# A change to a kernel

A Trainium2 kernel in Tile for eight cores. Each change is traced through the code before it is run; then its result is given, and at the end why.

## The inputs

From the reference program:

~~~python
D_MODEL = 1024
BATCH = 1
SEQ = 2048
DEPTH = 1
CHUNK = 64
MEM_LEN = 256
EPS = 1e-6
NEG = -1e30
FOX_HEAD_DIM = 64
D_FOX = 3 * D_MODEL // 4
FOX_HEADS = D_FOX // FOX_HEAD_DIM
Q_BLOCK = 128
D_S5 = 3 * D_MODEL // 4
S5_GROUP = 16
S5_GROUPS = D_S5 // S5_GROUP
S5_STATE = 64
D_MEM = D_MODEL // 2
MEM_HEADS = 4
MEM_HEAD_DIM = D_MEM // MEM_HEADS
N_BRANCH = 3
IN_SIZES = (D_FOX, D_FOX, D_FOX, FOX_HEADS, D_FOX,
            D_S5, D_S5,
            D_MEM, D_MEM,
            N_BRANCH * D_MODEL)
N_IN = sum(IN_SIZES)
kernel_name = "hybrid_fox_s5_memory_gated_block"
~~~

The reference program's inputs, by name, type and shape, before any split over the cores:

~~~text
x: bfloat16 [1, 2048, 1024]
mem: bfloat16 [1, 256, 1024]
g_norm: bfloat16 [1, 1024]
g_mem_norm: bfloat16 [1, 1024]
g_final: bfloat16 [1024]
w_in: bfloat16 [1, 1024, 8716]
b_forget: bfloat16 [1, 12]
b_merge: bfloat16 [1, 3072]
w_mem_kv: bfloat16 [1, 1024, 1024]
lam_re: bfloat16 [1, 48, 64]
lam_im: bfloat16 [1, 48, 64]
log_step: bfloat16 [1, 48]
s5_b_re: bfloat16 [1, 48, 64, 16]
s5_b_im: bfloat16 [1, 48, 64, 16]
s5_c_re: bfloat16 [1, 48, 16, 64]
s5_c_im: bfloat16 [1, 48, 16, 64]
s5_d: bfloat16 [1, 768]
w_glu: bfloat16 [1, 768, 768]
b_glu: bfloat16 [1, 768]
w_proj_fox: bfloat16 [1, 768, 1024]
w_proj_s5: bfloat16 [1, 768, 1024]
w_proj_mem: bfloat16 [1, 512, 1024]
w_out: bfloat16 [1, 1024, 1024]
~~~

## The kernel

This version passes the check below. Parts that the changes do not touch are left out, as marked.

~~~python
import contextlib
import numpy as np
import ml_dtypes
import concourse.bass as bass
from concourse import mybir
from concourse.libnrt import PhysicalAddress, get_dma_mask_from_physical, logical_to_physical_core_id
from concourse.kernels.custom_comms.mesh import tile_mesh_einops_device
AX = ("core_a", "core_b", "hbm")
BF = mybir.dt.bfloat16
FP = mybir.dt.float32
HF = mybir.dt.float16
ACT = mybir.ActivationFunctionType
OP = mybir.AluOpType
GROUPS = [list(range(8))]
D = 1024
EPS = 1e-6
NEG = -1e30
MAGIC = 12582912.0
TWO_PI = 6.2831850
O_Q, O_K, O_V, O_FL, O_GF, O_U, O_GS, O_QM, O_GM, O_GL = (
    0, 768, 1536, 2304, 2316, 3084, 3852, 4620, 5132, 5644)
def input_shard_spec():
    return {
        "w_mem_kv": (None, None, AX),
    }
# ... lines 26 to 59 left out
    return dict(ident=np.eye(128).astype(bf), tf=tf, tb=tb.astype(bf))
def kernel(tc, ins, outs):
    nc = tc.nc
    T = _tables()
# ... lines 64 to 66 left out
    V, S, G, PE, SY = nc.vector, nc.scalar, nc.gpsimd, nc.tensor, nc.sync
# ... lines 68 to 74 left out
    ET = mybir.EngineType
    with contextlib.ExitStack() as es, tc.manual_schedule(engines={ET.Activation}):
        cst = es.enter_context(tc.sbuf_pool(name="cst", bufs=1))
        tmp = es.enter_context(tc.sbuf_pool(name="tmp", bufs=2, side="right"))
        hp = es.enter_context(tc.sbuf_pool(name="hp", bufs=1, side="right"))
        wst = tc.alloc_tile_pool(name="wst", bufs=1, side="right")
        s5p = tc.alloc_tile_pool(name="s5p", bufs=1, side="right")
        psa = tc.alloc_tile_pool(name="psa", bufs=2, space=bass.MemoryType.PSUM)
        psb = []
        def ps_a():
            if psb:
                return psb[0].tile([128, 512], FP, name="pb", tag="a", bufs=6)
            return psa.tile([128, 512], FP, name="pa", tag="a", bufs=2)
        def ps_s():
            return psa.tile([128, 1024], FP, name="pss", tag="s", bufs=2)
        def ps_y():
            if psb:
                return psb[0].tile([128, 512], FP, name="pyb", tag="y", bufs=2)
            return psa.tile([128, 512], FP, name="py", tag="y", bufs=2)
        S.preload_act_table_set("natural_log_exp_and_others")
        xown = wst.tile([128, 2, D], BF, name="xown", tag="mx")
# ... lines 96 to 98 left out
        vecs = cst.tile([64, 128], BF, name="vecs")
        V.memset(vecs[:], 0.0)
        ident = cst.tile([128, 128], BF, name="ident")
        S.dma_start(out=ident[:], in_=dr["ident"][:, :])
        S.dma_start(out=vecs[0:8], in_=ins["g_norm"][0].rearrange("(m p) -> m p", p=128))
        S.dma_start(out=vecs[8:16], in_=ins["g_mem_norm"][0].rearrange("(m p) -> m p", p=128))
        S.dma_start(out=vecs[16:40], in_=ins["b_merge"][0].rearrange("(m p) -> m p", p=128))
        S.dma_start(out=vecs[40:46], in_=ins["b_glu"][0].rearrange("(m p) -> m p", p=128))
        tf = cst.tile([128, 407], FP, name="tf")
        S.dma_start(out=tf[:], in_=dr["tf"][bass.ds(pida, 1)].rearrange("o p f -> (o p) f"))
        kk, s_pm, s_mp, ic = tf[:, 0:17], tf[:, 17:18], tf[:, 18:19], tf[:, 19:275]
        tri, par = tf[:, 275:403], tf[:, 403:407]
        sp = tc.alloc_tile_pool(name="sp", bufs=1)
        def mine(ap):
            n = len(ap.shape)
            a = ap[bass.ds(pidg, 1)]
            return a.rearrange("o a b -> (o a) b") if n == 3 else a.rearrange("o a b c -> (o a) b c")
        lamn = sp.tile([18, 128], BF, name="lamn")
        SD = G.dma_start
# ... lines 118 to 123 left out
        lst = sp.tile([128, 6], BF, name="lst")
        SD(out=lst[:], in_=ins["log_step"][:, :].rearrange("o (g r) -> r o g", r=8)[bass.ds(pidg, 1)].rearrange("q o g -> (q o) g").to_broadcast([128, 6]))
        B1 = sp.tile([128, 6, 16], BF, name="B1")
        B2 = sp.tile([128, 6, 16], BF, name="B2")
# ... lines 128 to 133 left out
        cn = sp.tile([96, 128], BF, name="cn")
# ... lines 135 to 138 left out
        ident16 = cst.tile([128, 128], HF, name="ident16")
        V.tensor_copy(ident16[:], ident[:])
        identf = cst.tile([128, 128], FP, name="identf")
        V.tensor_copy(identf[:], ident[:])
        warm = cst.tile([128, 512], BF, name="warm")
        V.memset(warm[:], 0.0)
        def warm_up(n):
            for _ in range(n):
                p = ps_y()
                PE.matmul(p[:], warm[:, 0:128], warm[:], start=True, stop=True)
        warm_up(12)
        def load_w(c0, n, name):
            w = wst.tile([128, 8, 512], BF, name=name, tag="w", bufs=4)
            SY.dma_start(out=w[:, :, 0:n], in_=w_in[:, c0:c0 + n].rearrange("(k p) n -> p k n", p=128))
            return w
        CH = [("f", 0, 512), ("f", 512, 256)] + [("g", 512 * i, min(512, 4864 - 512 * i)) for i in range(10)]
        def load_chunk(i):
            b, o, n = CH[i]
            return load_w((O_GF if b == "f" else O_GS) + o, n, "wg%d" % i)
        wch = {i: load_chunk(i) for i in range(4)}
        memx = wst.tile([128, 2, D], BF, name="memx", tag="mx")
        SY.dma_start(out=memx[:], in_=ins["mem"][0].rearrange("(h p) d -> p h d", p=128))
        wkv = wst.tile([128, 8, 128], BF, name="wkv", tag="wkv", bufs=1)
        SY.dma_start(out=wkv[:], in_=ins["w_mem_kv"][0].rearrange("(k p) n -> p k n", p=128))
        def dyn(off, n):
            return w_in[:, bass.ds(off, n)].rearrange("(k p) n -> p k n", p=128)
        vecT = cst.tile([128, 46], FP, name="vecT")
        pt = psa.tile([128, 64], BF, name="ptv", tag="a", bufs=2)
# ... lines 167 to 169 left out
        lpar = cst.tile([128, 2], FP, name="lpar")
        V.tensor_scalar(lpar[:], par[:, 2:4], -1.0, 1.0e4, OP.add, OP.mult)
        epsc = cst.tile([128, 1], FP, name="epsc")
        V.memset(epsc[:], EPS)
        def rstd(ss, name):
            ms = tmp.tile([128, 1], FP, name="ms", tag="ms" + name)
            S.activation(ms[:], ss, ACT.Ln, bias=epsc[:], scale=1.0 / D)
            rs = tmp.tile([128, 1], FP, name="rs", tag="rs" + name)
            S.activation(rs[:], ms[:], ACT.Exp, scale=-0.5)
            return rs
        def norm_a(src, nm):
            sss = []
            for hh in range(2):
                ss = tmp.tile([128, 1], FP, name="ss", tag="ss" + nm)
                if hh == 0:
                    sq = tmp.tile([128, D], BF, name="sq", tag="sq", bufs=1)
                    S.activation(sq[:], src[:, hh, :], ACT.Square, accum_out=ss[:])
                else:
                    xn1 = tmp.tile([128, D], HF, name="xn", tag="xn")
# ... lines 189 to 191 left out
            for hh in range(2):
                rs = rstd(sss[hh][:], nm)
                xn = tmp.tile([128, D], HF, name="xn", tag="xn")
# ... lines 195 to 197 left out
        def norm_b(xs_, gcol, dst):
            pts = []
            for hh in range(2):
                pt = psa.tile([128, 8, 128], HF, name="ptx", tag="a", bufs=2)
                for k in range(8):
                    PE.transpose(pt[:, k, :], xs_[hh][:, k * 128:(k + 1) * 128], ident16[:])
                V.tensor_tensor(dst[:, 0:5, hh * 128:(hh + 1) * 128], pt[:, 0:5],
                                gcol[:, 0:5].unsqueeze(2).to_broadcast([128, 5, 128]), OP.mult)
                for k in range(5, 8):
                    S.activation(dst[:, k, hh * 128:(hh + 1) * 128], pt[:, k], ACT.Copy, scale=gcol[:, k:k + 1])
        start = contextlib.ExitStack()
        start.enter_context(tc.manual_schedule(engines={ET.DVE, ET.PE}))
        hown = wst.tile([128, 8, 256], HF, name="hown")
        norm_b(norm_a(xown, "x"), gnT, hown)
        warm_up(3)
        sgf = cst.tile([128, 8, 256], BF, name="sgf")
        sgs = cst.tile([128, 6, 256], BF, name="sgs")
        sgm = cst.tile([128, 4, 256], BF, name="sgm")
        qmT = cst.tile([128, 4, 256], HF, name="qmT")
        sgl = cst.tile([128, 24, 256], BF, name="sgl")
        def flat(ap):
            return ap.rearrange("p a b -> p (a b)")
# ... lines 220 to 245 left out
        gp = {}
        def gates(i):
            gates_mm(i)
            gates_ev(i)
        def gates_ev(i):
            b, o, n = CH[i]
            ev_tiles(b, o // 128, gp.pop(i), n // 128)
        def gates_mm(i):
            w = wch.pop(i)
            b, o, n = CH[i]
            p = gp[i] = ps_s()
            for j in range(n // 128):
                for k in range(8):
                    PE.matmul(p[:, j * 256:(j + 1) * 256], w[:, k, j * 128:(j + 1) * 128], hown[:, k, :],
                              start=(k == 0), stop=(k == 7))
        hall = hp.tile([128, 8, 8, 256], HF, name="hall", tag="hall")
# ... lines 262 to 264 left out
        pt = psa.tile([128, 18], BF, name="ptl", tag="a", bufs=2)
        PE.transpose(pt[:], lamn[:], ident[0:18, 0:18])
        lam = sp.tile([128, 18], FP, name="lam")
        V.tensor_copy(lam[:], pt[:])
        lr, li = lam[:, 0:6], lam[:, 6:12]
        dsk6 = cst.tile([128, 6], FP, name="dsk6")
        V.tensor_copy(dsk6[:], lam[:, 12:18])
        B2f = sp.tile([128, 6, 16], FP, name="B2f")
        V.tensor_scalar(B2f[:], B2[:], s_mp, None, OP.mult)
        S.preload_act_table_set("natural_log_exp_and_others")
        step = sp.tile([128, 6], FP, name="step")
        S.activation(step[:], lst[:], ACT.Exp)
        lrs = sp.tile([128, 6], FP, name="lrs")
        V.tensor_tensor(lrs[:], lr, step[:], OP.mult)
        magk = sp.tile([128, 6, 17], FP, name="magk")
        def b17(ap):
            return ap.unsqueeze(2).to_broadcast([128, 6, 17])
# ... lines 282 to 285 left out
        r0 = sp.tile([128, 6], FP, name="r0")
        t0 = sp.tile([128, 6], FP, name="t0")
        V.tensor_tensor(t0[:], li, step[:], OP.mult)
        y0 = sp.tile([128, 6], FP, name="y0")
        V.tensor_scalar(y0[:], t0[:], float(1.0 / (2 * np.pi)), None, OP.mult)
        def frac(y, shape, nm, pool):
            t = pool.tile(shape, FP, name="frt" + nm, tag="frt" + nm)
            V.tensor_scalar(t[:], y, MAGIC, None, OP.add)
            r = pool.tile(shape, FP, name="frr" + nm, tag="frr" + nm)
            V.scalar_tensor_tensor(r[:], t[:], MAGIC, y, OP.subtract, OP.subtract)
            return r
        nr0 = frac(y0[:], [128, 6], "a", sp)
        V.tensor_scalar(r0[:], nr0[:], 0.5, -0.5, OP.min, OP.max)
        V.tensor_scalar(r0[:], r0[:], -1.0, None, OP.mult)
        yk = sp.tile([128, 6, 17], FP, name="yk")
        V.tensor_tensor(yk[:], b17(r0[:]), kkb, OP.mult)
        rk = frac(yk[:], [128, 6, 17], "b", sp)
        y8 = sp.tile([128, 6], FP, name="y8")
        V.tensor_scalar(y8[:], r0[:], 8.0, None, OP.mult)
        r8 = frac(y8[:], [128, 6], "c", sp)
        cosT = s5p.tile([128, 6, 256], FP, name="cosT")
        sinT = s5p.tile([128, 6, 256], FP, name="sinT")
        for g in range(6):
            V.tensor_scalar(cosT[:, g, :], ic, r8[:, g:g + 1], -1.0, OP.mult, OP.mult)
        V.tensor_scalar(sinT[:], cosT[:], MAGIC, None, OP.add)
        rc = sp.tile([128, 6, 256], FP, name="rc")
        V.scalar_tensor_tensor(rc[:], sinT[:], MAGIC, cosT[:], OP.subtract, OP.subtract)
        def trig(r, shape, cos_t, sin_t):
            S.activation(sin_t, r, ACT.Sin, scale=-TWO_PI)
            S.activation(cos_t, r, ACT.Sin, scale=TWO_PI / 2)
            V.tensor_tensor(cos_t, cos_t, cos_t, OP.mult)
            V.tensor_scalar(cos_t, cos_t, -2.0, 1.0, OP.mult, OP.add)
        ck = sp.tile([128, 6, 17], FP, name="ck")
        sk = sp.tile([128, 6, 17], FP, name="sk")
        start.close()
        for i in range(2, 5):
            gates(i)
            wch[i + 4] = load_chunk(i + 4)
        wqkv = wst.tile([128, 8, 384], BF, name="wqkv")
        wu = wst.tile([128, 8, 99], BF, name="wu")
# ... lines 326 to 332 left out
        bfo = cst.tile([128, 3], BF, name="bfo")
        SY.dma_start(out=bfo[:], in_=ins["b_forget"][:, bass.ds(half_ * 3, 3)].to_broadcast([128, 3]))
        tb = cst.tile([128, 768], BF, name="tb")
# ... lines 336 to 338 left out
        gates_mm(5)
        trig(rk[:], None, ck[:], sk[:])
        trig(rc[:], None, cosT[:], sinT[:])
        Ar, Ai = ck, sk
        V.tensor_tensor(Ar[:], ck[:], magk[:], OP.mult)
        V.tensor_tensor(Ai[:], sk[:], magk[:], OP.mult)
        rho = cst.tile([128, 6], FP, name="rho")
        V.tensor_copy(rho[:], magk[:, :, 8])
        nre = sp.tile([128, 6], FP, name="nre")
        V.tensor_scalar(nre[:], Ar[:, :, 1], -1.0, None, OP.add)
        nim = Ai[:, :, 1]
        den = sp.tile([128, 6], FP, name="den")
        d2 = sp.tile([128, 6], FP, name="d2")
        V.tensor_tensor(den[:], lr, lr, OP.mult)
        V.tensor_tensor(d2[:], li, li, OP.mult)
        V.tensor_tensor(den[:], den[:], d2[:], OP.add)
        rden = sp.tile([128, 6], FP, name="rden")
        V.reciprocal(rden[:], den[:])
        fr = sp.tile([128, 6], FP, name="fr")
        fi = sp.tile([128, 6], FP, name="fi")
        fa = sp.tile([128, 6], FP, name="fa")
        V.tensor_tensor(fr[:], nre[:], lr, OP.mult)
        V.tensor_tensor(fa[:], nim, li, OP.mult)
        V.tensor_tensor(fr[:], fr[:], fa[:], OP.add)
        V.tensor_tensor(fr[:], fr[:], rden[:], OP.mult)
        V.tensor_tensor(fi[:], nim, lr, OP.mult)
# ... lines 365 to 367 left out
        def cmul(dst, a, p, b, q, op, shape, nm):
            t = sp.tile(shape, FP, name="cm" + nm, tag="cm" + nm)
            u = sp.tile(shape, FP, name="cn" + nm, tag="cn" + nm)
            V.tensor_tensor(t[:], a, p, OP.mult)
            G.tensor_tensor(u[:], b, q, OP.mult)
            V.tensor_tensor(dst, t[:], u[:], op)
# ... lines 374 to 376 left out
        Bb1 = sp.tile(s3, FP, name="Bb1")
        Bb2 = sp.tile(s3, FP, name="Bb2")
        cmul(Bb1[:], frb, B1[:], fib, B2f[:], OP.add, s3, "x")
        cmul(Bb2[:], frb, B2f[:], fib, B1[:], OP.subtract, s3, "x")
        Bb1h = sp.tile(s3, BF, name="Bb1h")
        V.tensor_copy(Bb1h[:], Bb1[:])
        def ab(tab, lo, n):
            return tab[:, :, lo:lo + n].unsqueeze(3).to_broadcast([128, 6, n, 16])
        def hbc(m, n):
            return m[:].unsqueeze(2).to_broadcast([128, 6, n, 16])
        memT = wst.tile([128, 8, 256], HF, name="memT", tag="memT", bufs=1)
        norm_b(mx_, gmT, memT)
        kvp = ps_a()
        for k in range(8):
            PE.matmul(kvp[:, 0:256], wkv[:, k, :], memT[:, k, :], start=(k == 0), stop=(k == 7))
        kvown = cst.tile([128, 256], HF, name="kvown")
        S.copy(kvown[:], kvp[:, 0:256])
        kvall = wst.tile([128, 8, 256], HF, name="kvall", tag="mx")
        tile_mesh_einops_device(tc, kvall[:], kvown[:], repeat="R p f -> S p R f", replica_groups=GROUPS)
        gates_ev(5)
        wch[9] = load_chunk(9)
        gates(6)
        wch[10] = load_chunk(10)
        gates(7)
        pt = psa.tile([128, 2, 96], BF, name="ptc", tag="a", bufs=2)
        PE.transpose(pt[:, 0, :], cn[:], ident[0:96, 0:96])
        PE.transpose(pt[0:64, 1, :], cn[:, 64:128], ident[0:96, 0:96])
        PE.transpose(pt[64:128, 1, :], cn[:, 0:64], ident[0:96, 0:96])
        C1 = sp.tile([128, 6, 16], FP, name="C1")
        C2 = sp.tile([128, 6, 16], FP, name="C2")
        V.tensor_scalar(C1[:].rearrange("p g h -> p (g h)"), pt[:, 0, :], s_pm, None, OP.mult)
        V.tensor_scalar(C2[:].rearrange("p g h -> p (g h)"), pt[:, 1, :], -1.0, None, OP.mult)
        EB = sp.tile([128, 6, 8, 16], BF, name="EB")
        CA = s5p.tile([128, 6, 9, 16], BF, name="CA")
        CJ = s5p.tile([128, 6, 8, 16], BF, name="CJ")
        s8, s9 = [128, 8, 16], [128, 9, 16]
        for g in range(6):
            def gb(tab, lo, n):
                return tab[:, g, lo:lo + n].unsqueeze(2).to_broadcast([128, n, 16])
            def hh_(m, n):
                return m[:, g, :].unsqueeze(1).to_broadcast([128, n, 16])
            cmul(EB[:, g], gb(Ar, 9, 8), hh_(Bb1, 8), gb(Ai, 9, 8), hh_(Bb2, 8), OP.add, s8, "e")
            cmul(CA[:, g], gb(Ar, 0, 9), hh_(C1, 9), gb(Ai, 0, 9), hh_(C2, 9), OP.add, s9, "c")
            cmul(CJ[:, g], gb(Ar, 1, 8), hh_(C2, 8), gb(Ai, 1, 8), hh_(C1, 8), OP.subtract, s8, "e")
        wch[11] = load_chunk(11)
        tile_mesh_einops_device(tc, hall[:].rearrange("p t k c -> p t (k c)"),
                                hown[:].rearrange("p k c -> p (k c)"),
                                repeat="R p f -> S p R f", replica_groups=GROUPS)
        gates(8)
        gates(9)
        E1 = s5p.tile([128, 6, 128], BF, name="E1")
        EJ = s5p.tile([128, 6, 128], BF, name="EJ")
        Gm = sp.tile([16, 6, 8, 16], BF, name="Gm")
        TP = s5p.tile([128, 6, 8, 16], BF, name="TP")
        G.memset(TP[:], 0.0)
        for g in range(6):
            pt = psa.tile([128, 128], BF, name="pte", tag="a", bufs=2)
            PE.transpose(pt[:], EB[:, g].rearrange("p t h -> p (t h)"), ident[:])
            V.tensor_copy(E1[:, g, :], pt[:])
            V.tensor_copy(EJ[:, g, 0:64], pt[:, 64:128])
            V.tensor_scalar(EJ[:, g, 64:128], pt[:, 0:64], -1.0, None, OP.mult)
            pg = ps_a()
            PE.matmul(pg[0:16, 0:128], Bb1h[:, g, :], CA[:, g, 0:8, :], start=True, stop=True)
            V.tensor_copy(Gm[:, g].rearrange("p k h -> p (k h)"), pg[0:16, 0:128])
        for t in range(8):
            G.dma_start(out=TP[t * 16:(t + 1) * 16, :, t:8, :], in_=Gm[:, :, 0:8 - t, :])
        def tp_diag():
            for g in range(6):
                tp = TP[:, g].rearrange("p t h -> p (t h)")
                V.scalar_tensor_tensor(tp, ident[:], dsk6[:, g:g + 1], tp, OP.mult, OP.add)
        gates(10)
        gates(11)
        S.preload_act_table_set("natural_log_exp_and_others")
        dpool = es.enter_context(tc.tile_pool(name="dpool", bufs=1, space=bass.MemoryType.DRAM))
        ud = dpool.tile([96, 8, 256], BF, name="ud", addr_space="Local")
        ust = wst.tile([128, 4096], BF, name="ust", tag="w", bufs=4)
        us = ust[0:96, 0:2048].rearrange("p (t c) -> p t c", t=8)
        UT = s5p.tile([128, 6, 256], BF, name="UT")
        flT = wst.tile([3, 16, 8, 16], FP, name="flT", tag="w", bufs=4)
        def proj(w_, m, j2, fills=()):
            fills = list(fills)
            p = ps_s()
            for h in range(2):
                j = 2 * j2 + h
                for k in range(8):
                    PE.matmul(p[0:m, h * 512:(h + 1) * 512], w_[:, k, 0:m], hall[:, 2 * j:2 * j + 2, k, :],
                              start=(k == 0), stop=(k == 7))
                    if k % 4 == 3 and fills:
                        for f in fills.pop(0):
                            f()
            return p
        def tbc(ap):
            return ap.rearrange("p (t b c) -> p t b c", t=4, b=16)
        def pbtc(tl, lo, hi, j2):
            return tl[lo:hi, :, 4 * j2:4 * j2 + 4, :].rearrange("p b t c -> p t b c")
        def pu(j2, *fills):
            p = proj(wu, 99, j2, fills)
            S.copy(us[:, 4 * j2:4 * j2 + 4, :].rearrange("p t c -> p (t c)"), p[0:96, :])
            V.tensor_copy(pbtc(flT, 0, 3, j2), tbc(p[96:99, :]))
            SY.dma_start(out=ud[:, 4 * j2:4 * j2 + 4], in_=us[:, 4 * j2:4 * j2 + 4, :])
            for t in range(4 * j2, 4 * j2 + 4):
                SY.dma_start(out=UT[t * 16:(t + 1) * 16], in_=ud[:, t, :].rearrange("(g h) c -> h g c", g=6))
        ysend = s5p.tile([128, 6, 256], BF, name="ysend")
        yg = cst.tile([128, 6, 256], BF, name="yg")
        scan = {}
        def s5_in(g):
            if g < 6:
                px = ps_y()
                PE.matmul(px[:, 0:256], E1[:, g, :], UT[:, g, :], start=True, stop=True)
                PE.matmul(px[:, 256:512], EJ[:, g, :], UT[:, g, :], start=True, stop=True)
                wa = tmp.tile([128, 256], FP, name="wa", tag="f1", bufs=6)
                wb = tmp.tile([128, 256], FP, name="wb", tag="f1", bufs=6)
                V.tensor_tensor(wa[:], px[:, 0:256], cosT[:, g, :], OP.mult)
                V.tensor_tensor(wb[:], px[:, 256:512], sinT[:, g, :], OP.mult)
                G.tensor_tensor(wa[:], wa[:], wb[:], OP.add)
                scan[g] = wa
            if g > 0:
                g -= 1
                wa = scan.pop(g)
                R = tmp.tile([128, 256], FP, name="R", tag="f1", bufs=6)
                V.tensor_tensor_scan(R[:], rho[:, g:g + 1].to_broadcast([128, 256]), wa[:], 0.0, OP.mult, OP.add)
                p1 = tmp.tile([128, 256], BF, name="p1", tag="p1", bufs=6)
                p2 = ust[:, 2048 + g * 256:2304 + g * 256]
                V.tensor_tensor(p1[:], R[:], cosT[:, g, :], OP.mult)
                G.tensor_tensor(p2, R[:], sinT[:, g, :], OP.mult)
                scan["o", g] = (p1[:], p2)
        def s5_out(g):
            p1, p2 = scan.pop(("o", g))
            py = ps_a()
            PE.matmul(py[:, 0:256], TP[:, g].rearrange("p t h -> p (t h)"), UT[:, g, :], start=True, stop=False)
            PE.matmul(py[:, 1:256], CA[:, g, 1:9, :], p1[:, 0:255], start=False, stop=False)
            PE.matmul(py[:, 1:256], CJ[:, g], p2[:, 0:255], start=False, stop=True)
            S.activation(ysend[:, g, :], py[:, 0:256], ACT.Gelu_apprx_tanh)
        ym = cst.tile([128, 4, 256], BF, name="ym")
        mstate = {}
        def mem_v():
            for h in range(4):
                pt = psa.tile([128, 2, 128], HF, name="ptm", tag="a", bufs=2)
                for i in range(2):
                    PE.transpose(pt[:, i, :], kvall[:, 4 + h, i * 128:(i + 1) * 128], ident16[:])
                V.tensor_copy(mvn[:, :, h, :], pt[:])
        def mem_qk(h, qh):
            p = ps_a()
            PE.matmul(p[:, 0:256], qmT[:, h, qh * 128:(qh + 1) * 128], kvall[:, h, :], start=True, stop=True)
            nm = tmp.tile([128, 1], FP, name="nm", tag="nm")
            V.tensor_reduce(nm[:], p[:, 0:256], axis=mybir.AxisListType.X, op=OP.max, negate=True)
            pe_ = mtmp[:, 3072 + 256 * ((2 * h + qh) % 4):3328 + 256 * ((2 * h + qh) % 4)]
            sm = tmp.tile([128, 1], FP, name="sm", tag="sm")
            S.activation(pe_, p[:, 0:256], ACT.Exp, bias=nm[:], accum_out=sm[:])
            V.reciprocal(sm[:], sm[:])
            V.tensor_scalar(pe_, pe_, sm[:], None, OP.mult)
            mstate[h, qh] = pe_
        def mem_pt(h, qh):
            pe_ = mstate.pop((h, qh))
            pt = psa.tile([128, 2, 128], HF, name="ptm", tag="a", bufs=2)
            for i in range(2):
                PE.transpose(pt[:, i, :], pe_[:, i * 128:(i + 1) * 128], ident16[:])
            V.tensor_copy(PT[:, h, :, qh * 128:(qh + 1) * 128], pt[:])
        def mem_pv(h):
            p = ps_a()
            for i in range(2):
                PE.matmul(p[:, 0:256], mvn[:, i, h, :], PT[:, h, i, :], start=(i == 0), stop=(i == 1))
            V.tensor_tensor(ym[:, h, :], p[:, 0:256], sgm[:, h, :], OP.mult)
        sp.release()
        big = tc.alloc_tile_pool(name="big", bufs=1, reuse_waits="tile")
        kf = big.tile([128, 16, 8, 16], HF, name="kf")
        ks = big.tile([128, 16, 8, 16], HF, name="ks")
        qf = big.tile([128, 16, 8, 16], HF, name="qf")
        qs = big.tile([128, 8, 4, 32], HF, name="qs")
        for t_ in (kf, ks, qf, qs):
            G.memset(t_[64:128], 0.0)
        for t_ in (qf, qs):
            G.memset(t_[64:67], 64.0)
        va = [big.tile([128, 16, 128], HF, name="vaf"), big.tile([128, 16, 128], HF, name="vas")]
        for v_ in va:
            G.memset(v_[:, :, 64:128], 1.0)
        vT = wst.tile([128, 16, 8, 16], HF, name="vT", tag="w", bufs=4)
        mtmp = wst.tile([128, 4096], HF, name="mtmp", tag="w", bufs=4)
        mvn = mtmp[:, 0:1024].rearrange("p (i h n) -> p i h n", i=2, h=4)
        PT = mtmp[:, 1024:3072].rearrange("p (h i q) -> p h i q", h=4, i=2)
        def pk(j2, *fills):
            p = proj(wk, 128, j2, fills)
            V.tensor_copy(pbtc(kf, 0, 64, j2), tbc(p[0:64, :]))
            S.copy(pbtc(ks, 0, 64, j2), tbc(p[64:128, :]))
        def pq(j2, *fills):
            p = proj(wq, 128, j2, fills)
            S.mul(pbtc(qf, 0, 64, j2), tbc(p[0:64, :]), 0.125)
            qt = tmp.tile([128, 512], FP, name="qt", tag="re", bufs=1)
            pj = p[64:128, :].rearrange("p (j e n) -> p j e n", j=2, e=2)
            V.tensor_scalar(qt[64:128, :].rearrange("p (j n) -> p j n", j=2), pj[:, :, 0, :], par[64:128, 0:1], None, OP.mult)
            for h in range(2):
                V.scalar_tensor_tensor(qs[0:64, :, 2 * j2 + h, :], pj[:, h, 1, :].rearrange("p (b c) -> p b c", b=8),
                                       par[64:128, 1:2], qt[64:128, h * 256:(h + 1) * 256].rearrange("p (b c) -> p b c", b=8),
                                       OP.mult, OP.add)
        def pv(j2, *fills):
            p = proj(wv, 128, j2, fills)
            V.tensor_copy(vT[:, :, 4 * j2:4 * j2 + 2, :].rearrange("p b t c -> p t b c"),
                          p[:, 0:512].rearrange("p (t b c) -> p t b c", t=2, b=16))
            S.copy(vT[:, :, 4 * j2 + 2:4 * j2 + 4, :].rearrange("p b t c -> p t b c"),
                   p[:, 512:1024].rearrange("p (t b c) -> p t b c", t=2, b=16))
        flt = big.tile([128, 2, 16], FP, name="flt")
        def fl_in():
            pfl = ps_a()
            for b in range(16):
                PE.transpose(pfl[:, 3 * b:3 * b + 3], flT[:, b].rearrange("p t c -> p (t c)"), identf[0:3, 0:3])
            f3 = big.tile([128, 16, 3], FP, name="f3")
            V.tensor_tensor(f3[:], pfl[:, 0:48].rearrange("p (b h) -> p b h", h=3),
                            bfo[:].unsqueeze(1).to_broadcast([128, 16, 3]), OP.add)
            V.tensor_copy(flt[:, 1, :], f3[:, :, 1])
            V.tensor_scalar(flt[:, 0, :], f3[:, :, 0], par[:, 2:3], None, OP.mult)
            V.scalar_tensor_tensor(flt[:, 0, :], f3[:, :, 2], par[:, 3:4], flt[:, 0, :], OP.mult, OP.add)
        def split3(dst, src, n, nm):
            r1 = tmp.tile([128, n], FP, name="sr1", tag="sr1" + nm)
            V.tensor_copy(dst[0], src)
            V.tensor_tensor(r1[:], src, dst[0], OP.subtract)
            V.tensor_copy(dst[1], r1[:])
            V.tensor_tensor(dst[2], r1[:], dst[1], OP.subtract)
        kaug = big.tile([128, 32, 4], HF, name="kaug")
        V.memset(kaug[:], 64.0)
        onesf = cst.tile([128, 128], FP, name="onesf")
        V.memset(onesf[:], 1.0)
        def forget():
            f2 = [128, 32]
            flf = flt[:].rearrange("p h b -> p (h b)")
            fab = big.tile(f2, FP, name="fab")
            S.preload_act_table_set("natural_log_exp_and_others")
            S.activation(fab[:], flf, ACT.Abs)
            S.activation(fab[:], fab[:], ACT.Exp, scale=-1.0)
            S.activation(fab[:], fab[:], ACT.Ln, bias=1.0)
            lf = big.tile(f2, FP, name="lf")
            V.scalar_tensor_tensor(lf[:], flf, 0.0, fab[:], OP.min, OP.subtract)
            return lf
        def forget_b(lf):
            f2 = [128, 32]
            pc = ps_a()
            PE.matmul(pc[:, 0:32], tri, lf[:], start=True, stop=True)
            PE.matmul(pc[:, 32:64], onesf[:], lf[:], start=True, stop=True)
            tot = big.tile(f2, FP, name="tot")
            V.tensor_copy(tot[:], pc[:, 32:64])
            incl = big.tile(f2, FP, name="incl")
            one16 = onesf[:, 0:16]
            for h in range(2):
                V.tensor_tensor_scan(incl[:, h * 16:(h + 1) * 16], one16, tot[:, h * 16:(h + 1) * 16], 0.0, OP.mult, OP.add)
            nF = big.tile(f2, FP, name="nF")
            V.tensor_tensor(nF[:], tot[:], incl[:], OP.subtract)
            V.tensor_tensor(nF[:], nF[:], pc[:, 0:32], OP.subtract)
            V.tensor_scalar(nF[:], nF[:], 1.0 / 64.0, None, OP.mult)
            split3([kaug[:, :, i] for i in range(3)], nF[:], 32, "k")
        def kaug_in(h, *q4s):
            kt = (kf, ks)[h]
            for q4 in q4s:
                p = ps_a()
                for i in range(4):
                    PE.matmul(p[64:68, i * 128:(i + 1) * 128], kaug[:, h * 16 + q4 * 4 + i, :], ident16[:],
                              start=True, stop=True)
                S.copy(kt[64:68, q4 * 4:q4 * 4 + 4].rearrange("p b t c -> p (b t c)"), p[64:68, :])
        def v_in(*bs):
            for b in bs:
                pt = psa.tile([128, 4, 128], HF, name="ptw", tag="a", bufs=2)
                for i in range(4):
                    PE.transpose(pt[:, i, :], vT[:, b + i].rearrange("p t c -> p (t c)"), ident16[:])
                V.tensor_copy(va[0][:, b:b + 4, 0:64], pt[:, :, 0:64])
                S.copy(va[1][:, b:b + 4, 0:64], pt[:, :, 64:128])
        def pass1_units(per, q0):
            return sum(-(-128 * per * (q0 + i + 1) // 512) for i in range(4)) + 1
        def pass1(qt, kt, nb, span, msk, qb0):
            mx = tmp.tile([128, 4, 4], FP, name="mx", tag="mx")
            V.memset(mx[:], -3.0e38)
            for i in range(4):
                qb = qb0 + i
                nk = span * (qb + 1)
                for a in range(0, nk, 512):
                    m = min(512, nk - a)
                    last = a + m == nk
                    p = ps_a()
                    PE.matmul(p[:, 0:m], qt[:, qb].rearrange("p a b -> p (a b)"),
                              kt[:].rearrange("p b t c -> p (b t c)")[:, a:a + m], start=True, stop=not last)
                    if last:
                        PE.matmul(p[:, m - span:m], ident[:], msk, start=False, stop=True)
                    V.reduce_max(mx[:, i, a // 512:a // 512 + 1], p[:, 0:m], axis=mybir.AxisListType.X)
                    if not (last and i == 3):
                        yield
            m4 = tmp.tile([128, 4], FP, name="m4", tag="m4")
            V.tensor_reduce(m4[:], mx[:], axis=mybir.AxisListType.X, op=OP.max, negate=True)
            qa = tmp.tile([128, 4, 4], HF, name="qa", tag="qa")
            V.memset(qa[:], 64.0)
            V.tensor_scalar(qa[:, :, 3], m4[:], 1.0 / 64.0, None, OP.mult)
            yield
            p = ps_a()
            for i in range(4):
                PE.matmul(p[64:68, i * 128:(i + 1) * 128], qa[:, i, :], ident16[:], start=True, stop=True)
            S.copy(qt[64:68, qb0:qb0 + 4].rearrange("p b t c -> p (b t c)"), p[64:68, :])
            yield
        def qk_exp(qt, kt, per, mskT, qb0, kb):
            qv = qt[:, qb0:qb0 + 4].rearrange("p b t c -> p (b t c)")
            p = ps_a()
            pb = tmp.tile([128, 512], HF, name="pb", tag="pb", bufs=6)
            d = max(kb // per - qb0, 0)
            o = 128 * d
            diag = kb // per >= qb0
            PE.matmul(p[:, o:512], kt[:, kb].rearrange("p t c -> p (t c)"), qv[:, o:512], start=True, stop=not diag)
            if diag:
                PE.matmul(p[:, o:o + 128], ident[:], mskT(kb % per), start=False, stop=True)
            S.activation(pb[:, o:512], p[:, o:512], ACT.Exp)
            return pb, o
        def av(py, vt, kb, nkb, pb, o):
            PE.matmul(py[:, o:512], vt[:, kb, :], pb[:, o:512], start=(kb == 0), stop=(kb == nkb - 1))
        def recip_f(py):
            rc_ = tmp.tile([64, 512], FP, name="rcp", tag="rcp")
            S.activation(rc_[:], py[64:128, :], ACT.Ln)
            S.activation(rc_[:], rc_[:], ACT.Exp, scale=-1.0)
            return [rc_]
        def recip_s(py):
            ln = tmp.tile([64, 512], FP, name="rcp", tag="rcp")
            S.activation(ln[:], py[64:128, :], ACT.Ln)
            rcs = []
            for e in range(2):
                re = lat.tile([64, 512], FP, name="re%d" % e)
                S.activation(re[:], ln[:], ACT.Exp, scale=-1.0, bias=lpar[0:64, e:e + 1])
                rcs.append(re)
            return rcs
        def ev_f(py, rcs, qb0):
            V.tensor_tensor(yf[qb0 // 8][0:64].rearrange("p t (b c) -> p b t c", b=8)[:, qb0 % 8:qb0 % 8 + 4],
                            py[0:64].rearrange("p (b t c) -> p b t c", b=4, t=8),
                            rcs[0][:].rearrange("p (b t c) -> p b t c", b=4, t=8), OP.mult)
        def ev_s(py, rcs, qb0):
            dst = yf[qb0 // 4][64:128].rearrange("p (j e) (b c) -> p e b j c", e=2, b=4)
            for e in range(2):
                V.tensor_tensor(dst[:, e], py[0:64].rearrange("p (b j c) -> p b j c", b=4, j=4),
                                rcs[e][:].rearrange("p (b j c) -> p b j c", b=4, j=4), OP.mult)
        jobs = []
        for s_, q0 in ((0, 0), (0, 4), (1, 0), (0, 8), (1, 4), (0, 12)):
            if s_:
                jobs.append((qs, ks, va[1], 2, lambda i: mshT[:, i, :], q0, ev_s, pass1(qs, ks, 8, 256, msh, q0)))
            else:
                jobs.append((qf, kf, va[0], 1, lambda i: maskT, q0, ev_f, pass1(qf, kf, 16, 128, mask, q0)))
        steps = [(i, kb) for i, j in enumerate(jobs) for kb in range(j[3] * (j[5] + 4))]
        first = {}
# ... lines 715 to 717 left out
        for i, j in enumerate(jobs):
            us_ = [i] * pass1_units(j[3], j[5])
            units += us_[:-1] if i == 0 else us_[:3] + [i - 1] + us_[3:-1]
        units.append(len(jobs) - 1)
        state = dict(u=0)
        def p1_units(n):
            for _ in range(n):
                if state["u"] < len(units):
                    next(jobs[units[state["u"]]][7])
                    state["u"] += 1
        ends = {i: 1 + max(x for x, t in enumerate(units) if t == i) for i in first}
        def due(n, u0):
            return max([0] + [u0 + -(-(ends[i] - u0) * (n + 1) // max(1, f - 6)) for i, f in first.items() if f > n])
        left = [3, 3]
        def finish_a(py, evac, qb0):
            return (recip_f if evac is ev_f else recip_s)(py)
        def finish_b(rcs, py, evac, qb0):
            evac(py, rcs, qb0)
            hh = qb0 // (8 if evac is ev_f else 4)
            left[hh] -= 1
            if not left[hh]:
                send_half(hh)
        def attend(extra):
            pys = {}
            u0 = state["u"]
            fa, fb, lag = [], [], []
            def flush(n, w):
                if fb and fb[0][0] <= n - 3 * w:
                    _n, rcs, d = fb.pop(0)
                    finish_b(rcs, *d)
                if fa and fa[0][0] <= n - 2 * w:
                    _n, d = fa.pop(0)
                    fb.append((n, finish_a(*d), d))
            def late_av(n):
                end, *a = lag.pop(0)
                av(*a)
                if end:
                    fa.append((n, end))
            for n, (i, kb) in enumerate(steps):
                qt, kt, vt, per, mskT, qb0, evac, _ = jobs[i]
                nkb = per * (qb0 + 4)
                if kb == 0:
                    pys[i] = ps_y()
                e = qk_exp(qt, kt, per, mskT, qb0, kb)
                p1_units(due(n, u0) - state["u"])
                for f in extra.get(n, ()):
                    f()
                flush(n, 1)
                lag.append(((pys[i], evac, qb0) if kb + 1 == nkb else None, pys[i], vt, kb, nkb) + e)
                if len(lag) > 2:
                    late_av(n)
            while lag:
                late_av(len(steps))
            while fa or fb:
                flush(len(steps), 0)
        late = contextlib.ExitStack()
        late.enter_context(tc.manual_schedule(engines={ET.DVE, ET.PE}))
        lf_ = []
        def L(f, *a):
            return lambda: f(*a)
        def mpt(h):
            return [L(mem_pt, h, 0), L(mem_pt, h, 1)]
        def U(n):
            return L(p1_units, n)
        mem_v()
        pu(0, [L(mem_qk, 0, 0)], [L(mem_qk, 0, 1)], [L(mem_qk, 1, 0)], [L(mem_qk, 1, 1)])
        pu(1, mpt(0), [L(mem_qk, 2, 0)], [L(mem_qk, 2, 1)], mpt(1))
        pk(0, [L(mem_pv, 0), L(mem_qk, 3, 0)], [L(mem_qk, 3, 1)], [fl_in, lambda: lf_.append(forget())], mpt(2))
        pk(1, [tp_diag] + mpt(3), [L(mem_pv, 1)], [lambda: forget_b(lf_[0]), L(mem_pv, 2)], [L(s5_in, 0)])
        pq(0, [L(s5_in, 1), L(kaug_in, 0, 0)], [L(mem_pv, 3)], [L(s5_in, 2), L(kaug_in, 0, 1)], [L(kaug_in, 0, 2)])
        pq(1, [L(s5_in, 3), L(kaug_in, 0, 3)], [L(kaug_in, 1, 0)], [L(s5_in, 4), L(kaug_in, 1, 1)], [L(s5_in, 5)])
        pv(0, [L(s5_in, 6), L(kaug_in, 1, 2)], [L(s5_out, 0), U(1)], [L(s5_out, 1), U(1)], [L(s5_out, 2), U(2)])
        pv(1, [L(s5_out, 3), U(1)], [L(s5_out, 4), U(1), L(kaug_in, 1, 3)], [L(s5_out, 5), U(2)], [U(1)])
        wga = hp.tile([128, 16384], BF, name="wga", tag="hall")
        wglu = wga[:, 0:4608].rearrange("p (g n) -> p g n", g=6)
        wps = wga[:, 4608:10752].rearrange("p (g n) -> p g n", g=6)
        wpm = wga[:, 10752:14848].rearrange("p (k n) -> p k n", k=4)
        SY.dma_start(out=wglu, in_=ins["w_glu"][0].rearrange("(g p) n -> p g n", p=128))
        SY.dma_start(out=wps, in_=ins["w_proj_s5"][0].rearrange("(g p) n -> p g n", p=128))
        SY.dma_start(out=wpm, in_=ins["w_proj_mem"][0].rearrange("(k p) n -> p k n", p=128))
        tile_mesh_einops_device(tc, yg[:].rearrange("p g c -> p (g c)"), ysend[:].rearrange("p g c -> p (g c)"),
                                rearrange="R (S h) f -> S (R h) f", replica_groups=GROUPS)
        S.preload_act_table_set("natural_log_exp_and_others")
        p1_units(2)
        v_in(0)
        p1_units(1)
        v_in(4)
        p1_units(1)
        v_in(8)
        p1_units(1)
        v_in(12)
        psa.release()
        psb.append(es.enter_context(tc.tile_pool(name="psb", bufs=2, space=bass.MemoryType.PSUM, reuse_waits="tile")))
        s5p.release()
        wst.release()
        lat = es.enter_context(tc.sbuf_pool(name="lat", bufs=1, side="right", reuse_waits="tile"))
        wfo = lat.tile([128, 16, D], BF, name="wfo")
        wpf = wfo[:, 0:8, :].rearrange("p (P a) n -> p P a n", a=2)
# ... lines 816 to 822 left out
        gfin = lat.tile([128, D], BF, name="gfin")
        SY.dma_start(out=gfin[:], in_=ins["g_final"][:].unsqueeze(0).to_broadcast([128, D]))
        xre = lat.tile([128, 2, D], BF, name="xre")
        SY.dma_start(out=xre[:], in_=xv[bass.ds(pid, 1)].rearrange("o c h d -> (o c) h d"))
        yf = [lat.tile([128, 8, 128], BF, name="yf%d" % i) for i in range(2)]
        yfa = [lat.tile([128, 8, 128], BF, name="yfa%d" % i) for i in range(2)]
        mg = [[lat.tile([128, 4, 128], BF, name="mg%d%d" % (a, b)) for b in range(2)] for a in range(2)]
        ma = lat.tile([128, 8, 256], BF, name="ma")
        ys = cst.tile([128, 6, 256], BF, name="ys")
        zs = {}
        def glu(i):
            p = ps_a()
            z = lat.tile([128, 512], FP, name="z", tag="z", bufs=2)
            for a in range(2):
# ... lines 837 to 840 left out
            for a in range(2):
                V.tensor_scalar(z[:, a * 256:(a + 1) * 256], p[:, a * 256:(a + 1) * 256], bgT[:, 2 * i + a:2 * i + a + 1],
                                -80.0, OP.add, OP.max)
            S.activation(z[:], z[:], ACT.Exp, scale=-1.0)
            S.activation(z[:], z[:], ACT.Ln, bias=1.0)
# ... lines 846 to 850 left out
        def glu_b(i):
            yy, z = zs[i]
            V.tensor_tensor(yy, yy, z[:], OP.mult)
        def send_half(hh):
            tile_mesh_einops_device(tc, yfa[hh][:], yf[hh][:], rearrange="R p S f -> S p R f", replica_groups=GROUPS)
        def merge(m):
            p = ps_a()
            cs = slice(m * 128, (m + 1) * 128)
            for g in range(6):
                PE.matmul(p[:, 0:256], wps[:, g, cs], ys[:, g, :], start=(g == 0), stop=(g == 5))
            for h in range(4):
                PE.matmul(p[:, 256:512], wpm[:, h, cs], ym[:, h, :], start=(h == 0), stop=(h == 3))
            t1 = tmp.tile([128, 256], FP, name="t1", tag="f1", bufs=6)
            V.tensor_tensor(t1[:], p[:, 0:256], sgl[:, 8 + m, :], OP.mult)
            t2 = tmp.tile([128, 256], FP, name="t2", tag="f1", bufs=6)
            V.tensor_tensor(t2[:], p[:, 256:512], sgl[:, 16 + m, :], OP.mult)
            G.tensor_tensor(ma[:, m, :], t2[:], t1[:], OP.add)
        mgs, outp = {}, {}
        def rows(hh):
            return slice(hh * 128, (hh + 1) * 128)
        def gate_y(hh):
            yx = tmp.tile([128, 8, 128], BF, name="yx", tag="xn")
            for q in range(2):
                V.tensor_tensor(yx[:, 4 * q:4 * q + 4], yfa[hh][:, 4 * q:4 * q + 4], sgf[:, 4 * q:4 * q + 4, rows(hh)], OP.mult)
            mgs[hh] = yx
        ns_ = len(steps)
        extra = {16: [L(glu, 0)], 22: [L(glu_b, 0), L(glu, 1)], 28: [L(glu_b, 1), L(glu, 2)], 34: [L(glu_b, 2)]}
        for m in range(3):
# ... lines 879 to 883 left out
        opc = hp.tile([128, 2, 2, 8, 512], BF, name="opc", tag="hall")
        ov = outs[0][0].rearrange("(h c t) (n d) -> h n c t d", h=2, t=8, n=2)
        def deliver(hh, oo):
            for arm in tc.SwitchCoreId([ET.Pool]):
                r = arm.logical % 8
                phys = [logical_to_physical_core_id(arm.logical - r + q, arm.node_id_4) for q in range(8)]
# ... lines 890 to 897 left out
            with tc.If(pid == 0):
                for n in range(2):
                    SY.dma_start(out=ov[hh, n], in_=opc[:, hh, n])
        coll = contextlib.ExitStack()
        cc = coll.enter_context(tc.collective(replica_groups=GROUPS, shared_outs=[opc[:]], sems=4))
        def fox(hh, m4):
            yx = mgs[hh]
            p = ps_y()
            for m in range(4):
                for r in range(8):
                    PE.matmul(p[:, m * 128:(m + 1) * 128], wpf[:, r // 2, r % 2, (4 * m4 + m) * 128:(4 * m4 + m + 1) * 128],
                              yx[:, r, :], start=(r == 0), stop=(r == 7))
            t1 = tmp.tile([128, 4, 128], FP, name="t1", tag="rcp")
            V.tensor_tensor(t1[:], p[:].rearrange("p (m c) -> p m c", m=4), sgl[:, 4 * m4:4 * m4 + 4, rows(hh)], OP.mult)
            V.tensor_tensor(mg[hh][m4][:], t1[:], ma[:, 4 * m4:4 * m4 + 4, rows(hh)], OP.add)
        def out_mm(hh, n):
            if n == 0:
                outp[hh] = (lat.tile([128, D], FP, name="xs%d" % hh), tmp.tile([128, 2], FP, name="s2", tag="s2"))
            xs, s2 = outp[hh]
            p = ps_a()
            ns = slice(n * 512, (n + 1) * 512)
            for k in range(8):
                PE.matmul(p[:], mg[hh][k // 4][:, k % 4, :], wo[:, k, ns], start=(k == 0), stop=(k == 7))
            V.tensor_tensor(xs[:, ns], p[:], xre[:, hh, ns], OP.add)
            sq = tmp.tile([128, D], BF, name="sq", tag="sq", bufs=1)
            S.activation(sq[:, ns], xs[:, ns], ACT.Square, accum_out=s2[:, n:n + 1])
        def finals(hh):
            xs, s2 = outp[hh]
            ss = tmp.tile([128, 1], FP, name="ss", tag="sso")
            V.tensor_tensor(ss[:], s2[:, 0:1], s2[:, 1:2], OP.add)
            rs = rstd(ss[:], "o")
            oo = [tmp.tile([128, 512], BF, name="oo", tag="oo%d" % n) for n in range(2)]
            for n in range(2):
                ns = slice(n * 512, (n + 1) * 512)
                V.scalar_tensor_tensor(oo[n][:], xs[:, ns], rs[:], gfin[:, ns], OP.mult, OP.mult)
            deliver(hh, [o[:] for o in oo])
# ... lines 934 to 948 left out
~~~

## The check

Each version is built for the chip and then run in the instruction-level simulator with its race detector on. The run must end, and the outputs must be finite and agree with the reference within bounds. A version can fail by a data race, a semaphore race, a deadlock, NaN or inf, wrong values, a read of memory that it has not written, or a refusal by the build. The simulator fills memory that was never written with NaN and refuses most reads of bytes that still belong to an earlier tile. Tile gives a tile its slot at its first write; tiles of one tag take their slots in the order in which the code first writes them, while other ready work may be reordered; a deadlock over slots is found when the kernel is built. The race detector takes semaphore waits and drains, with what follows from them, as order. Queue order serves between TensorE's matmuls and transposes, except in the row-tile case below; on another engine it does not order a compute instruction's write after an earlier compute instruction's read, whatever the distance. It also counts as data races, when nothing orders them, two engines on one PSUM bank and 32-partition quadrant, reads included; two matmuls from different row tiles of one tiling mode into one bank and quadrant; and two Pool instructions in which different Q7 cores both read or both write the same 16 partitions, the cores being counted from each operand's start partition. A wait on an engine's compute instruction covers its earlier compute instructions. Most reads of SBUF or PSUM bytes last written under another tensor's name are refused, padding included.

## Change 1, to the kernel above

~~~diff
--- before.py
+++ after.py
@@ -384,6 +384,9 @@
             return tab[:, :, lo:lo + n].unsqueeze(3).to_broadcast([128, 6, n, 16])
         def hbc(m, n):
             return m[:].unsqueeze(2).to_broadcast([128, 6, n, 16])
+        gates_ev(5)
+        wch[9] = load_chunk(9)
+        gates(6)
         memT = wst.tile([128, 8, 256], HF, name="memT", tag="memT", bufs=1)
         norm_b(mx_, gmT, memT)
         kvp = ps_a()
@@ -393,9 +396,6 @@
         S.copy(kvown[:], kvp[:, 0:256])
         kvall = wst.tile([128, 8, 256], HF, name="kvall", tag="mx")
         tile_mesh_einops_device(tc, kvall[:], kvown[:], repeat="R p f -> S p R f", replica_groups=GROUPS)
-        gates_ev(5)
-        wch[9] = load_chunk(9)
-        gates(6)
         wch[10] = load_chunk(10)
         gates(7)
         pt = psa.tile([128, 2, 96], BF, name="ptc", tag="a", bufs=2)
@@ -422,6 +422,8 @@
         tile_mesh_einops_device(tc, hall[:].rearrange("p t k c -> p t (k c)"),
                                 hown[:].rearrange("p k c -> p (k c)"),
                                 repeat="R p f -> S p R f", replica_groups=GROUPS)
+        late = contextlib.ExitStack()
+        late.enter_context(tc.manual_schedule(engines={ET.DVE, ET.PE}))
         gates(8)
         gates(9)
         E1 = s5p.tile([128, 6, 128], BF, name="E1")
@@ -443,7 +445,7 @@
         def tp_diag():
             for g in range(6):
                 tp = TP[:, g].rearrange("p t h -> p (t h)")
-                V.scalar_tensor_tensor(tp, ident[:], dsk6[:, g:g + 1], tp, OP.mult, OP.add)
+                G.scalar_tensor_tensor(tp, ident[:], dsk6[:, g:g + 1], tp, OP.mult, OP.add)
         gates(10)
         gates(11)
         S.preload_act_table_set("natural_log_exp_and_others")
@@ -472,7 +474,7 @@
         def pu(j2, *fills):
             p = proj(wu, 99, j2, fills)
             S.copy(us[:, 4 * j2:4 * j2 + 4, :].rearrange("p t c -> p (t c)"), p[0:96, :])
-            V.tensor_copy(pbtc(flT, 0, 3, j2), tbc(p[96:99, :]))
+            S.copy(pbtc(flT, 0, 3, j2), tbc(p[96:99, :]))
             SY.dma_start(out=ud[:, 4 * j2:4 * j2 + 4], in_=us[:, 4 * j2:4 * j2 + 4, :])
             for t in range(4 * j2, 4 * j2 + 4):
                 SY.dma_start(out=UT[t * 16:(t + 1) * 16], in_=ud[:, t, :].rearrange("(g h) c -> h g c", g=6))
@@ -502,7 +504,7 @@
                 scan["o", g] = (p1[:], p2)
         def s5_out(g):
             p1, p2 = scan.pop(("o", g))
-            py = ps_a()
+            py = ps_y()
             PE.matmul(py[:, 0:256], TP[:, g].rearrange("p t h -> p (t h)"), UT[:, g, :], start=True, stop=False)
             PE.matmul(py[:, 1:256], CA[:, g, 1:9, :], p1[:, 0:255], start=False, stop=False)
             PE.matmul(py[:, 1:256], CJ[:, g], p2[:, 0:255], start=False, stop=True)
@@ -516,7 +518,7 @@
                     PE.transpose(pt[:, i, :], kvall[:, 4 + h, i * 128:(i + 1) * 128], ident16[:])
                 V.tensor_copy(mvn[:, :, h, :], pt[:])
         def mem_qk(h, qh):
-            p = ps_a()
+            p = ps_y()
             PE.matmul(p[:, 0:256], qmT[:, h, qh * 128:(qh + 1) * 128], kvall[:, h, :], start=True, stop=True)
             nm = tmp.tile([128, 1], FP, name="nm", tag="nm")
             V.tensor_reduce(nm[:], p[:, 0:256], axis=mybir.AxisListType.X, op=OP.max, negate=True)
@@ -547,7 +549,8 @@
             G.memset(t_[64:128], 0.0)
         for t_ in (qf, qs):
             G.memset(t_[64:67], 64.0)
-        va = [big.tile([128, 16, 128], HF, name="vaf"), big.tile([128, 16, 128], HF, name="vas")]
+        vab = big.tile([128, 2, 16, 128], HF, name="vab")
+        va = [vab[:, 0], vab[:, 1]]
         for v_ in va:
             G.memset(v_[:, :, 64:128], 1.0)
         vT = wst.tile([128, 16, 8, 16], HF, name="vT", tag="w", bufs=4)
@@ -570,10 +573,7 @@
                                        OP.mult, OP.add)
         def pv(j2, *fills):
             p = proj(wv, 128, j2, fills)
-            V.tensor_copy(vT[:, :, 4 * j2:4 * j2 + 2, :].rearrange("p b t c -> p t b c"),
-                          p[:, 0:512].rearrange("p (t b c) -> p t b c", t=2, b=16))
-            S.copy(vT[:, :, 4 * j2 + 2:4 * j2 + 4, :].rearrange("p b t c -> p t b c"),
-                   p[:, 512:1024].rearrange("p (t b c) -> p t b c", t=2, b=16))
+            (S.copy if j2 else V.tensor_copy)(pbtc(vT, 0, 128, j2), tbc(p[:]))
         flt = big.tile([128, 2, 16], FP, name="flt")
         def fl_in():
             pfl = ps_a()
@@ -632,11 +632,10 @@
                 S.copy(kt[64:68, q4 * 4:q4 * 4 + 4].rearrange("p b t c -> p (b t c)"), p[64:68, :])
         def v_in(*bs):
             for b in bs:
-                pt = psa.tile([128, 4, 128], HF, name="ptw", tag="a", bufs=2)
+                pt = psa.tile([128, 4, 128], HF, name="ptw", tag="y", bufs=2)
                 for i in range(4):
                     PE.transpose(pt[:, i, :], vT[:, b + i].rearrange("p t c -> p (t c)"), ident16[:])
-                V.tensor_copy(va[0][:, b:b + 4, 0:64], pt[:, :, 0:64])
-                S.copy(va[1][:, b:b + 4, 0:64], pt[:, :, 64:128])
+                (S.copy if b % 8 else V.tensor_copy)(vab[:, :, b:b + 4, 0:64], pt[:].rearrange("p b (h d) -> p h b d", h=2))
         def pass1_units(per, q0):
             return sum(-(-128 * per * (q0 + i + 1) // 512) for i in range(4)) + 1
         def pass1(qt, kt, nb, span, msk, qb0):
@@ -764,14 +763,12 @@
                     f()
                 flush(n, 1)
                 lag.append(((pys[i], evac, qb0) if kb + 1 == nkb else None, pys[i], vt, kb, nkb) + e)
-                if len(lag) > 2:
+                if len(lag) > 3:
                     late_av(n)
             while lag:
                 late_av(len(steps))
             while fa or fb:
                 flush(len(steps), 0)
-        late = contextlib.ExitStack()
-        late.enter_context(tc.manual_schedule(engines={ET.DVE, ET.PE}))
         lf_ = []
         def L(f, *a):
             return lambda: f(*a)
@@ -787,7 +784,7 @@
         pq(0, [L(s5_in, 1), L(kaug_in, 0, 0)], [L(mem_pv, 3)], [L(s5_in, 2), L(kaug_in, 0, 1)], [L(kaug_in, 0, 2)])
         pq(1, [L(s5_in, 3), L(kaug_in, 0, 3)], [L(kaug_in, 1, 0)], [L(s5_in, 4), L(kaug_in, 1, 1)], [L(s5_in, 5)])
         pv(0, [L(s5_in, 6), L(kaug_in, 1, 2)], [L(s5_out, 0), U(1)], [L(s5_out, 1), U(1)], [L(s5_out, 2), U(2)])
-        pv(1, [L(s5_out, 3), U(1)], [L(s5_out, 4), U(1), L(kaug_in, 1, 3)], [L(s5_out, 5), U(2)], [U(1)])
+        pv(1, [L(s5_out, 3), U(1)], [L(s5_out, 4), U(1), L(kaug_in, 1, 3)], [L(s5_out, 5), L(S.preload_act_table_set, "natural_log_exp_and_others"), U(2)], [U(1)])
         wga = hp.tile([128, 16384], BF, name="wga", tag="hall")
         wglu = wga[:, 0:4608].rearrange("p (g n) -> p g n", g=6)
         wps = wga[:, 4608:10752].rearrange("p (g n) -> p g n", g=6)
@@ -797,7 +794,6 @@
         SY.dma_start(out=wpm, in_=ins["w_proj_mem"][0].rearrange("(k p) n -> p k n", p=128))
         tile_mesh_einops_device(tc, yg[:].rearrange("p g c -> p (g c)"), ysend[:].rearrange("p g c -> p (g c)"),
                                 rearrange="R (S h) f -> S (R h) f", replica_groups=GROUPS)
-        S.preload_act_table_set("natural_log_exp_and_others")
         p1_units(2)
         v_in(0)
         p1_units(1)
~~~

### Trace

**Step 1. Hunks in order.**
- `gates_ev(5)`, `load_chunk(9)` and `gates(6)` move ahead of `memT`/`norm_b(mx_, ...)`. They touch tags "s", "w" and whatever `ev_tiles` uses.
- `late`, the manual order for DVE and PE, now opens before `gates(8)`.
- `tp_diag` moves from V to G, on TP, ident and dsk6.
- The `flT` copy in `pu` moves from V to S.
- `s5_out` and `mem_qk` take PSUM from `ps_y()` instead of `ps_a()`.
- `vaf` and `vas` become one tile `vab` with two views.
- `pv` uses one copy, on V for j2=0 and on S for j2=1.
- `v_in` takes a tag "y" tile and makes one copy, alternating V and S.
- The lag in `attend` grows from 2 to 3.
- The table preload moves into the third fill of `pv(1)`.

**Step 2. Moved gates.** `gates_mm(5)` stays before `trig`. Does `gates(6)` find its weights and PSUM? The loop `for i in range(2, 5)` loads chunks 6, 7 and 8, so `wch[6]` exists. Tag "w" has 4 buffers. Chunk 9 takes chunk 5's slot, last read by `gates_mm(5)`, which is already written. Tag "s" has two slots of two banks. Chunk 5 holds one until `gates_ev(5)`, and chunk 6 takes the other. Chunk 10 still follows `gates(6)`. `memT` depends on none of this, and the two mesh calls keep their order, kvall then hall. The body of `ev_tiles` is left out. The `mx_` tiles simply live a little longer, and the printed lines show no sharing of tag "xn" with the gates. The move closes on the order of chunk numbers.

**Step 3. Earlier manual order.** Can DVE or PE in code order wait on something later in code? PE order is gates 8, gates 9, then per g a transpose of `EB`, a matmul with `Bb1h` and `CA`, then gates 10 and 11, then `mem_v`. `EB` and `CA` are written by the `cmul` calls above. With tag "a" at 2 slots, each g uses `pt` then `pg`. At g=1 `pt` needs the slot of `pt` at g=0, whose readers are the three V copies of that trip. Those stand earlier in DVE's order.

`V.memset(kaug[:], 64.0)` is now fixed in DVE order and may need bytes of released `sp`. The accessors of `sp` end with `Gm`, read by the `G.dma_start` loop into TP, which comes before `sp.release()` and depends only on earlier instructions. Nothing there waits on `kaug`. `sgl` and the other gate outputs are also earlier. No cycle forms. The closing of `late` is not printed, but it was not printed before either, and the old opening line is removed, so it is opened once.

**Step 4. `tp_diag` on Pool.** The operands are `ident` (SBUF bf16, [128,128]), `dsk6[:, g:g+1]` (SBUF fp32), and `tp`, which is SBUF and in place. None is PSUM, so the Trainium skill's rule that GpSimd cannot touch PSUM (PSUM page) is kept. Does Pool have `scalar_tensor_tensor`? The Trainium skill does not say, so this stays an open build risk. As to order, TP is written by a Pool memset, then by DMAs at 16t partitions, then by `tp_diag`. The memset and `tp_diag` both start at partition 0, so core k keeps partitions 16k to 16k+15 in both. The DMA writes and the later PE reads in `s5_out` go through tracked tile dependencies. `tp_diag` is called in `pk(1)`, and the first `s5_out(0)` is in `pv(0)`, so the data precedes its reader. The six g trips touch disjoint columns. On order and values it holds.

**Step 5. `flT` on ScalarE.** The source `p[96:99, :]` starts at partition 96 and the destination is partitions 0 to 2. Both copies of that PSUM tile are now ACT, so two engines no longer read it. Shapes are [3,4,16,16] on both sides. `flT` is still first written after `ust` and before `vT`, so the order on tag "w" is mtmp, ust, flT, vT as before. `fl_in` runs in `pk(0)`, after both `pu` calls have written all 8 t values.

**Step 6. `ps_y` users.** Tags a, s and y take 2 + 4 + 2 = 8 banks, unchanged. The [128,4,128] HF tile of `v_in` is 1024 bytes, inside one bank. Could slots on "y" jam? `mem_qk(0,0)` and `(0,1)` take both, and `(1,0)` waits for the reduce and the exp of `(0,0)`. Both are earlier in DVE and ACT code order. In `pq` and `pv(0)` the sequence is px 0 to 5, then py 0 to 5. px's readers are two V multiplies written straight after it. py's reader is the Gelu, next in ACT order. `s5_in(6)` takes no px because `g < 6` fails. All three matmuls of `s5_out` go into one bank, start first on columns 0:256, then accumulation on 1:256. TensorE matmuls complete in program order, so the group holds. `v_in(0)` needs py(4)'s slot, freed by its Gelu.

**Step 7. `vab`, `pv`, `v_in`.** `vab` is 2·16·128·2 = 8192 bytes, the sum of the two old tiles, so there is no growth. `v_[:, :, 64:128]` on a view [128,16,128] fits, as does `vt[:, kb, :]`. In `pv` the destination `pbtc(vT, 0, 128, j2)` is [128,4,16,16] and the source 1024 columns split as (4,16,16). For j2=0, t is 0..3; for j2=1, 4..7, so all of `vT` is written.

In `v_in`, destination `vab[:, :, b:b+4, 0:64]` is [128,2,4,64]. The source "p b (h d) -> p h b d" gives the same, with h=0 columns 0..63 into view 0 and h=1 into view 1, as the old pair did. b=0 and 8 go to V; b=4 and 12 go to S. All 16 blocks are filled. Columns 64:128 come from the two memsets. The PSUM reads are HF and the writes are SBUF. One engine now reads each bank instead of two.

**Step 8. Lag 3.** A `pb` tile is written at step n while n-1, n-2 and n-3 remain to be consumed, so four are live against six buffers. For py: job 0 is steps 0..3; its last `av` is issued at n=6, `finish_a` at 8, `finish_b` at 11. Job 2 starts at step 12, with its first `av` at 15. Job 1 ends at step 11, `av` 14, finish 16 and 19; job 3 starts at 20 and writes at 23. Two slots suffice. At the last steps `while lag` drains, then `flush(len(steps), 0)` pops the rest.

`send_half(0)` needs jobs 0, 1 and 2. Job 2 ends at step 19, `av` 22, finish 24, send at 27, one step later than before. Do extras read `yfa[0]` before that? The printed extras at 16, 22, 28 and 34 are only glu. The other lines are left out, and no printed line reads `yfa` earlier than 27.

**Step 9. Preload.** It now stands after `s5_out(5)`, the last Gelu, in the same fill list. After it come ACT copies, and Copy sits in every set according to the Trainium skill's ScalarE page. The Exp and Ln uses follow in `attend`. Each list entry is called as `f()`, which `L` gives.

**Step 10. Weighing.** No ordering or value fault follows from the printed lines. The riskiest new access is Pool's in-place read and write of TP. It closes on the call position in `pk(1)` before `s5_out` in `pv(0)`, and on all operands starting at partition 0 in SBUF. What remains is that instruction's acceptance on Pool, and the unprinted extras of `attend`. The forecast is that the version will pass.

Verdict before the run: it passes the check (chance of passing: 77 in 100).

### Result

The version was refused by the build.

~~~text
ValueError: I-1282: Engine Pool is invalid for TensorScalarPtr instruction. Must be DVE. A scalar_tensor_tensor runs only on the Vector engine (DVE), and the compiler refuses the program. Use nc.vector.scalar_tensor_tensor
~~~

## Trying a fix

Step 4 of the trace left this open as a build risk. The error on I-1282 names engine Pool and a TensorScalarPtr instruction that must be on DVE; the changed line in `tp_diag`, `G.scalar_tensor_tensor(tp, ident[:], dsk6[:, g:g + 1], tp, ...)`, is the only such call on `G`. It returns to `V`.

~~~diff
--- before.py
+++ after.py
@@ -446,5 +446,5 @@
             for g in range(6):
                 tp = TP[:, g].rearrange("p t h -> p (t h)")
-                G.scalar_tensor_tensor(tp, ident[:], dsk6[:, g:g + 1], tp, OP.mult, OP.add)
+                V.scalar_tensor_tensor(tp, ident[:], dsk6[:, g:g + 1], tp, OP.mult, OP.add)
         gates(10)
         gates(11)
~~~

The one refused instruction is back on the engine that the message asks for, as in the passing kernel, with the same operands and call position. No space changes. A second fault may have been hidden, since the build stopped here: the earlier manual order of DVE and PE, the PSUM tags "a" and "y", or the lag of 3 could still close a cycle. The trace's counts for these look sound. Chance of passing: 77 in 100.

The patched version passed the check.

The run confirms that putting `tp_diag` back on `V` ends the refusal and that no second fault stood behind it. The patched version was not run on a chip. The patch cures the fault. It gives up one line of the change, the move of this arithmetic from DVE to Pool, and keeps the other hunks, none of which a run tested alone. The printed code shows no other place to mend.

## Why change 1 failed

The rule that decides the case comes from the build's message: a scalar_tensor_tensor runs only on DVE. Operand memory, partitions and order play no part in it. Before the change these lines were protected because the same arithmetic stood on `V`.

On a chip. The build refuses this version, so no program exists and nothing reaches a chip.

The trace in hindsight. Step 4 reached the right line and asked the right question, whether Pool has `scalar_tensor_tensor`, and left it as "an open build risk". It then went on to order and partitions. Step 10 called the TP access the riskiest and let it close on "the call position in `pk(1)` before `s5_out` in `pv(0)`" and on operands in SBUF at partition 0. That settles order and reach, but not whether Pool has the instruction.

Step 10 still listed "that instruction's acceptance on Pool" among what remains, yet it forecast a pass at 77 in 100, so it gave that open point too little weight. The printed code gave a warning: every other printed `scalar_tensor_tensor` (in `frac`, `rc`, `pq`, `fl_in`, `forget`, `finals`) is on `V`, while the printed calls on `G` are `tensor_tensor`, `memset` and DMA. That is a hint and no proof, but it is enough to weigh the risk far higher.

The slot, lag and shape counts of steps 6 to 8 recount correctly, and the patched version passed with those hunks in place. One placement in step 6 is wrong: it puts px 0 to 5 and py 0 to 5 "In `pq` and `pv(0)`", but `s5_in(0)` runs in `pk(1)`, and `s5_out(3)` to `s5_out(5)` run in `pv(1)`. The order, all px before all py, is as stated, so the slot argument stands.

To carry over. When a change moves an instruction to another engine, check that the new engine has that very instruction, apart from its operands and order; a `scalar_tensor_tensor` runs only on DVE and the build refuses it elsewhere.
